# A change to a kernel

A Trainium2 kernel in raw Bass. Each change is traced through the code before it is run; then its result is given, and at the end why.

## The inputs

From the reference program:

~~~python
D_MODEL = 2048
BATCH = 1
SEQ = 256
DEPTH = 2
N_A_LAYERS = DEPTH // 2
N_B_LAYERS = DEPTH - N_A_LAYERS
HEAD_DIM = 128
N_HEADS = D_MODEL // HEAD_DIM
DILATED_GROUPS = ((128, 1), (512, 4), (2048, 16))
N_GROUPS = len(DILATED_GROUPS)
ATTN_BLOCK = 128
CONV_WIDTH = 31
D_FF = 4 * D_MODEL
PLE_DIM = 256
ROPE_THETA = 10000.0
LN_EPS = 1e-5
DEEPNORM_ALPHA = (2 * DEPTH) ** 0.25
DEEPNORM_BETA = (8 * DEPTH) ** -0.25
kernel_name = "yoco_conformer_dilated_hybrid"
_drawn_inputs = setup_inputs
def setup_inputs(seed: int = 0) -> dict:
    key = jax.random.key(seed)
    ks = jax.random.split(key, 24)
    f32 = jnp.float32
    D = D_MODEL
    def w(k, shape, fan_in, scale=1.0):
        return jax.random.normal(k, shape, f32) * (fan_in ** -0.5) * scale
    def gain(k, shape):
        return 1.0 + 0.02 * jax.random.normal(k, shape, f32)
    def bias(k, shape):
        return 0.02 * jax.random.normal(k, shape, f32)
    x = jax.random.normal(ks[0], (BATCH, SEQ, D), f32)
    p = jax.random.normal(ks[1], (DEPTH, BATCH, SEQ, PLE_DIM), f32)
    offsets = jax.random.randint(ks[2], (BATCH, 1), 0, 1024, dtype=jnp.int32)
    positions = (jnp.arange(SEQ, dtype=jnp.int32)[None, :] + offsets).astype(jnp.int32)
    w_k = w(ks[10], (D, D), D)
    w_v = w(ks[11], (D, D), D, DEEPNORM_BETA)
    w_kv = jnp.concatenate([w_k, w_v], axis=-1)
    return {
        "x": x,
        "p": p,
        "positions": positions,
        "conv_w_in": w(ks[3], (N_A_LAYERS, D, 2 * D), D),
        "conv_b_in": bias(ks[4], (N_A_LAYERS, 2 * D)),
        "conv_dw": w(ks[5], (N_A_LAYERS, CONV_WIDTH, 1, D), CONV_WIDTH),
        "conv_dw_b": bias(ks[6], (N_A_LAYERS, D)),
        "conv_ln_g": gain(ks[7], (N_A_LAYERS, D)),
        "conv_ln_b": bias(ks[8], (N_A_LAYERS, D)),
        "conv_w_out": w(ks[9], (N_A_LAYERS, D, D), D, DEEPNORM_BETA),
        "kv_ln_g": gain(ks[12], (D,)),
        "kv_ln_b": bias(ks[13], (D,)),
        "w_kv": w_kv,
        "attn_w_q": w(ks[14], (N_B_LAYERS, D, N_GROUPS * D), D),
        "attn_w_o": w(ks[15], (N_B_LAYERS, D, D), D, DEEPNORM_BETA),
        "ln1_g": gain(ks[16], (DEPTH, D)),
        "ln1_b": bias(ks[17], (DEPTH, D)),
        "mlp_up": w(ks[18], (DEPTH, D, D_FF), D),
        "mlp_down": w(ks[19], (DEPTH, D_FF, D), D_FF, DEEPNORM_BETA),
        "ln2_g": gain(ks[20], (DEPTH, D)),
        "ln2_b": bias(ks[21], (DEPTH, D)),
        "ple_proj": w(ks[22], (DEPTH, PLE_DIM, D), PLE_DIM),
        "ple_gate": w(ks[23], (DEPTH, D, D), D),
    }
def setup_inputs(seed=0):
    import zlib
    import numpy as np
    out = dict(_drawn_inputs(seed))
    spreads = {}
    factors = {'conv_b_in': 8.0,
     'conv_dw_b': 7.144,
     'conv_ln_g': 8.0,
     'conv_ln_b': 8.0,
     'kv_ln_g': 8.0,
     'kv_ln_b': 8.0}
    for name, (base, spread) in spreads.items():
        noise = np.random.default_rng([zlib.crc32(name.encode()), seed]).standard_normal(out[name].shape)
        drawn = base * np.exp(spread * noise) if base else spread * noise
        out[name] = __import__('jax').numpy.asarray(drawn.astype(out[name].dtype))
    for name, factor in factors.items():
        out[name] = (out[name] * factor).astype(out[name].dtype)
    return out
~~~

## The kernel

This version passes the check below. Parts that the changes do not touch are left out, as marked.

~~~python
from contextlib import ExitStack
import numpy as np
import concourse.bass as bass
from concourse import mybir
F32 = mybir.dt.float32
F32R = mybir.dt.float32r
BF16 = mybir.dt.bfloat16
I32 = mybir.dt.int32
ALU = mybir.AluOpType
ACT = mybir.ActivationFunctionType
P = 128
D = 2048
T = 256
TT = T // P
KT = D // P
F = 4 * D
COLS = 512
CHUNKS = D // COLS
PIECES = 8
KP = KT // PIECES
RAW = 4
TAPS = 31
PAD = TAPS - 1
HD = 128
HALF = HD // 2
HEADS = D // HD
HPU = COLS // HD
WINDOWS = ((128, 1), (512, 4), (2048, 16))
G = len(WINDOWS)
# ... lines 30 to 33 left out
SCALE = float(HD) ** -0.5
MASKED = -3.0e38
KEYS = (P, T)
PARAMS = TAPS + 3
UNITS = dict(conv=8, conv_out=4, mlp0=32, proj0=0, gate0=4, kv=8, q=12, attn_out=4, mlp1=32, proj1=0, gate1=4)
UNIT, QUARTER, GROUP, HIGH, ROWS = {}, {}, {}, {}, {}
_u = _q = 0
for _s, _n in UNITS.items():
    UNIT[_s], QUARTER[_s] = _u, _q
    _u += _n
    _q += 2 * _n if _n else 1
NORMS = ("conv_ln", "ln1_0", "ln2_0", "kv_ln", "ln1_1", "ln2_1")
ALL = TT * CHUNKS
_g = _h = _r = 0
for _s, _n in (("x", ALL), ("conv_ln", ALL), ("ln1_0", ALL), ("p0", TT), ("mlp0", 4 * ALL), ("ln2_0", ALL),
               ("gate0", ALL), ("kv_ln", ALL), ("k", ALL), ("o", ALL), ("ln1_1", ALL), ("p1", TT),
               ("mlp1", 4 * ALL), ("ln2_1", ALL)):
    GROUP[_s], HIGH[_s], ROWS[_s] = _g, _h, _r
    _g += _n
    _h += _n if _s != "k" else 0
    _r += _n if _s in NORMS else 0
def taken(u, t):
    return TT * u + t + 1
# ... lines 57 to 65 stand in the diff
class Count:
    def __init__(self, engine, sem):
        self.engine, self.sem, self.n, self.off = engine, sem, 0, 0
    def mark(self, instruction):
        instruction.then_inc(self.sem, 1)
        self.n += 1
        return self.n
    def wait(self, value):
        self.engine.wait_ge(self.sem, self.off + value)
    def link(self, instruction):
        self.wait(self.mark(instruction))
    def enter(self, i, by):
        self.off, self.by, self.at = i * by, by, self.n
    def leave(self, rounds):
        assert self.n - self.at == self.by, (self.n - self.at, self.by)
        self.off, self.n = 0, self.at + self.by * rounds
def trunk(nc, A, out):
    with ExitStack() as ctx:
# ... lines 84 to 93 left out
        SPLIT = KT * T * 4
# ... lines 95 to 98 left out
        a_hi = at("a_hi", [P, KT, T], F32R, r_a)
        a_lo = at("a_lo", [P, KT, T], F32R, r_a + SPLIT)
        o_tok = at("o_tok", [P, TT, D], F32, r_a)
        q_t = at("q_t", [P, G, HPU, T], F32, r_a + SPLIT)
        q_rot = at("q_rot", [P, TT, COLS], F32, r_a + SPLIT + G * HPU * T * 4)
        r_b = region(2 * SPLIT)
        b_hi = at("b_hi", [P, KT, T], F32R, r_b)
        b_lo = at("b_lo", [P, KT, T], F32R, r_b + SPLIT)
# ... lines 107 to 109 left out
        mask_f = at("mask_f", [P, G * sum(KEYS)], F32, r_b + SPLIT)
# ... lines 111 to 113 left out
        k_t = at("k_t", [P, HEADS, T], F32, r_g)
        r_v = region(TT * D * 4)
        v_tok = at("v_tok", [P, TT, D], F32, r_v)
# ... lines 117 to 124 left out
        r_s = region(2 * G * sum(KEYS) * 4)
        s_tok = at("s_tok", [P, TT, COLS], F32, r_s)
        p_hi = at("p_hi", [P, PLE // P, T], F32R, r_s + 4096)
        p_lo = at("p_lo", [P, PLE // P, T], F32R, r_s + 6144)
        silu = at("silu", [P, 2, 4, P], F32, r_s)
        u_pad = at("u_pad", [P, 2, PAD + T], F32, r_s)
        sig = at("sig", [P, 2, T], F32, r_s + 2304)
        c_copy = at("c_copy", [P, 2, T], F32, r_s + 4352)
        taps = at("taps", [P, 2, PARAMS], F32, r_s + 6400)
        soft = at("soft", [P, 2, G * sum(KEYS)], F32, r_s)
        mask = at("mask", [P, G * sum(KEYS)], BF16, region(G * sum(KEYS) * 2))
        ident = small("ident", [P, P])
        cos_t = small("cos_t", [P, TT, HALF])
        sin_t = small("sin_t", [P, TT, HALF])
        nsin_t = small("nsin_t", [P, TT, HALF])
        r_rot = region(COLS * 4)
        rot_tmp = at("rot_tmp", [P, COLS], F32, r_rot)
        p_tok = at("p_tok", [P, TT, PLE], F32, r_rot)
        stats = small("stats", [P, TT, 8, 6])
        mean_var = small("mean_var", [P, TT, 2])
        std = small("std", [P, TT])
        rstd = small("rstd", [P, TT])
        row_max = small("row_max", [P, 2, TT])
        neg_max = small("neg_max", [P, 2, TT])
        row_sum = small("row_sum", [P, 2, TT])
        row_inv = small("row_inv", [P, 2, TT])
        eps = small("eps", [P, 1])
        assert place["at"] <= nc.sbuf_top, (place["at"], nc.sbuf_top)
        bank = ctx.enter_context(nc.psum_tensor("bank", [P, 8, COLS], F32))
        def pair(n):
            return bank[:, 2 * (n % 2):2 * (n % 2) + 2, :]
        def group_out(g):
# ... lines 157 to 163 stand in the diff
        hi_done = sem("hi_done")
        lo_done = sem("lo_done")
        used = sem("used")
        first_done = sem("first_done")
        tile_free = sem("tile_free")
        x_landed = [sem(f"x_landed{i}") for i in range(CHUNKS)]
        const_landed = sem("const_landed")
        rows_landed = sem("rows_landed")
        p_landed = sem("p_landed")
        gain_landed = sem("gain_landed")
        params_turned = sem("params_turned")
        params_done = sem("params_done")
        angles_done = sem("angles_done")
        sines_done = sem("sines_done")
        mask_done = sem("mask_done")
        rows_ready = sem("rows_ready")
        group_done = sem("group_done")
        group_hi = sem("group_hi")
# ... lines 182 to 196 left out
        q_turned = sem("q_turned")
        q_copied = sem("q_copied")
        scores_done = sem("scores_done")
        soft_ready = sem("soft_ready")
        exp_done = sem("exp_done")
        prob_done = sem("prob_done")
        prob_turned = sem("prob_turned")
        prob_copied = sem("prob_copied")
        o_done = sem("o_done")
        o_stored = sem("o_stored")
# ... lines 207 to 226 left out
        def seen(t, g=0):
            return G * sum(KEYS[:t]) + g * KEYS[t]
        def prob_t(b):
            return soft[:, b, seen(1, 1):seen(1, 1) + sum(KEYS)]
        block = ctx.enter_context(nc.Block())
        @block.sync
        def _(sp):
            def piece(source, q, e, first=False):
                dst = raw[:, e % RAW, :, :]
                if source.shape[1] != KP:
                    dst = dst.rearrange("p k (h n) -> p (k h) n", h=2)
                if not first:
                    sp.wait_ge(lo_done, 4 * q + e - (RAW - 1))
                sp.dma_start(dst, source).then_inc(landed[e % RAW], 16)
# ... lines 241 to 257 left out
            def conv_piece(i, e, first=False):
                rows_ = slice(2 * KP * (e // 2), 2 * KP * (e // 2 + 1))
                piece(w_in[:, rows_, bass.ds(i * (COLS // 2) + e % 2 * D, COLS // 2)], 2 * i, e, first)
            for e in range(PIECES):
                conv_piece(0, e, first=e < RAW)
# ... lines 263 to 269 left out
            with sp.Fori(0, BLOCKS) as i:
                for g in range(G):
                    unit(w_q, QUARTER["q"] + 2 * g + 2 * G * i, g * D + i * COLS)
# ... lines 273 to 278 left out
        def _(pool):
            pool.dma_start(ident[:, :], A["consts"][:, 0:P]).then_inc(const_landed, 16)
# ... lines 281 to 287 left out
            def load_gains(k):
                for dst, row in zip((gain, shift), norm_rows[k]):
                    pool.dma_start(dst[:, :], row.partition_broadcast(P)).then_inc(gain_landed, 16)
# ... lines 291 to 301 left out
            for k in range(1, len(NORMS)):
                if k == NORMS.index("ln1_1"):
                    pool.wait_ge(soft_ready, HEADS)
# ... lines 305 to 309 left out
        def _(act):
            step = Count(act, act_step)
            def split_hi(q, e, turned, first=False):
                slot = (e + turned) % PIECES
                act.wait_ge(landed[e % RAW], 16 * (q + e // RAW) + 16)
                if not first:
                    act.wait_ge(used, 4 * q + e - (PIECES - 1))
                nc.scalar.activation(w_hi[:, slot, :, :], raw[:, e % RAW, :, :], ACT.Copy).then_inc(hi_done, 1)
# ... lines 318 to 320 left out
            def group_to_hi(g, t, dst, kt, off=0, blocks=4):
                act.wait_ge(group_done, off + g + 1)
                nc.scalar.activation(dst[:, kt:kt + blocks, tile(t)], group_out(g)[:, 0:blocks, :], ACT.Copy).then_inc(group_hi, 1)
# ... lines 324 to 326 left out
            def norm_to_hi(k, t):
                for c in range(CHUNKS):
                    g = GROUP[NORMS[k]] + CHUNKS * t + c
                    if k == 0:
# ... lines 331 to 334 left out
                        nc.scalar.activation(a_hi[:, 4 * c:4 * c + 4, tile(t)], silu[:, g % 2, :, :], ACT.Copy).then_inc(group_hi, 1)
                    else:
                        group_to_hi(g, t, a_hi, 4 * c)
                    if NORMS[k].startswith("ln1"):
                        nc.scalar.activation(x_tok[:, t, chunk(c)], x_tok[:, t, chunk(c)], ACT.Copy, scale=ALPHA).then_inc(scaled, 1)
# ... lines 340 to 352 left out
            for c in range(CHUNKS):
                for t in range(TT):
                    group_to_hi(GROUP["x"] + TT * c + t, t, a_hi, 4 * c)
                split_hi(0, 2 * c, 0, first=True)
                split_hi(0, 2 * c + 1, 0, first=True)
            act.wait_ge(const_landed, 64)
            nc.scalar.activation(mask[:, :], mask_f[:, :], ACT.Copy).then_inc(mask_done, 1)
# ... lines 360 to 362 left out
            def conv_store(j, half):
                act.wait_ge(conv_turned, j + 1)
                nc.scalar.activation(v_tok[:, :, bass.ds(j * T, T)], bank[:, 6 + half, :].rearrange("p (t n) -> p t n", t=TT),
                                     ACT.Copy).then_inc(conv_stored, 1)
            def conv_copy(j, half, first=False):
                act.wait_ge(conv_done, 2 * j + 2)
                if not first:
                    act.wait_ge(conv_turned, j)
                nc.scalar.activation(c_copy[:, :, :], bank[:, 4 + half, :].rearrange("p (k t) -> p k t", t=T),
                                     ACT.Copy).then_inc(conv_copied, 1)
            def conv_unit(j, q, half, first=False, store=True):
# ... lines 374 to 378 left out
                if not first:
                    act.wait_ge(tile_free, TT * j)
                for k in range(2):
                    nc.scalar.activation(sig[:, k, :], pair(half)[:, k, T:2 * T], ACT.Sigmoid,
# ... lines 383 to 385 left out
            conv_unit(0, 0, 0, first=True, store=False)
            conv_unit(1, 2, 1, store=False)
            conv_copy(0, 0, first=True)
# ... lines 389 to 392 left out
            last = UNITS["conv"] - 1
            conv_store(last - 1, 0)
            conv_copy(last, 1)
            conv_store(last, 1)
# ... lines 397 to 405 left out
            def sums_done(u, q, t):
                if t == 0:
                    act.wait_ge(first_done, u - UNIT["conv_out"] + 1)
                else:
                    act.wait_ge(used, 4 * q + 8)
            def project(layer):
                proj = f"proj{layer}"
                for c in range(CHUNKS):
                    act.wait_ge(used, 4 * QUARTER[proj] + c + 1)
                    nc.scalar.activation(v_tok[:, :, chunk(c)], pair(c), ACT.Copy).then_inc(proj_stored, 1)
                for e in range(4):
                    split_hi(QUARTER[proj] + 2, e, parity(proj))
            def mlp(layer):
                stage = f"mlp{layer}"
                def slab(s, first=False, last=False):
                    for c in range(2 * CHUNKS):
                        q, u = QUARTER[stage] + 2 * c + 16 * s, UNIT[stage] + c + 8 * s
# ... lines 423 to 425 left out
                        def rectify(t):
                            sums_done(u, q, t)
                            nc.scalar.activation(s_tok[:, t, :], pair(UNIT[stage] + c)[:, t, :], ACT.Relu).then_inc(relu_done, 1)
                        if c < CHUNKS:
                            rectify(0)
                        if last and c == 2 * CHUNKS - 1:
# ... lines 432 to 434 left out
                        if first and c == 0:
# ... lines 436 to 440 left out
                slab(0, first=True)
                with act.Fori(1, F // D - 1) as s:
                    slab(s)
                slab(F // D - 1, last=True)
            def ple(layer):
                gate = f"gate{layer}"
                for c in range(CHUNKS):
                    q, u = QUARTER[gate] + 2 * c, UNIT[gate] + c
# ... lines 449 to 451 left out
                    def gate_tile(t):
# ... lines 453 to 458 left out
                        nc.scalar.activation(s_tok[:, t, :], pair(u)[:, t, :], ACT.Sigmoid).then_inc(gate_done, 1)
                        act.wait_ge(x_new, n + 1)
                        if layer == 0:
                            nc.scalar.activation(x_tok[:, t, chunk(c)], s_tok[:, t, :], ACT.Copy).then_inc(x_kept, 1)
# ... lines 463 to 466 left out
                    if layer == 0 and c == CHUNKS - 1:
                        last_unit(NORMS.index("kv_ln"), q, parity(gate), evacuate=gate_tile, extra=lambda: to_b(c))
                        return
                    more = range(PIECES) if c < CHUNKS - 1 else ()
                    gate_tile(0)
                    splits(q, parity(gate), more[0:7])
                    gate_tile(1)
                    splits(q, parity(gate), more[7:8])
            add_units("conv_out", NORMS.index("ln1_0"))
            mlp(0)
            ple(0)
            plain_units("kv", UNITS["kv"])
            def exps(h):
                act.wait_ge(soft_ready, h + 1)
                for t in range(TT):
                    s = soft[:, h % 2, seen(t):seen(t, G)]
                    nc.scalar.activation(s, s, ACT.Exp, bias=neg_max[:, h % 2, t:t + 1],
# ... lines 484 to 494 stand in the diff
                    h = HPU * (i - 1)
                    if i and gap in SCORES:
                        exps(h + SCORES[gap])
                    if i and gap in TURN_P:
                        copy_probs(h + TURN_P[gap])
                    if i and gap in PV:
# ... lines 501 to 508 stand in the diff
                for c in range(CHUNKS):
                    group_to_hi(GROUP["o"] + CHUNKS * t + c, t, b_hi, 4 * c)
            add_units("attn_out", NORMS.index("ln1_1"))
            mlp(1)
            ple(1)
        @block.vector
        def _(dve):
            step = Count(dve, dve_step)
            link, mark = step.link, step.mark
            def split_lo(q, e, turned):
                slot = (e + turned) % PIECES
                dve.wait_ge(hi_done, 4 * q + e + 1)
                nc.vector.tensor_tensor(w_lo[:, slot, :, :], raw[:, e % RAW, :, :], w_hi[:, slot, :, :],
                                        ALU.subtract).then_inc(lo_done, 1)
            def splits(q, turned, pieces):
                for e in pieces:
                    split_lo(q + 2, e, turned)
# ... lines 526 to 531 left out
            def norm(k, t, parts, src, dst, with_lo=True):
# ... lines 533 to 537 left out
                def centre(c):
                    return mark(nc.vector.scalar_tensor_tensor(dst[:, t, chunk(c)], src[:, t, chunk(c)], mean_var[:, t, 0:1],
                                                               gain[:, chunk(c)], ALU.subtract, ALU.mult))
                centred = centre(0)
                for c in range(CHUNKS):
                    after = centre(c + 1) if c + 1 < CHUNKS else None
                    step.wait(centred)
                    nc.vector.scalar_tensor_tensor(dst[:, t, chunk(c)], dst[:, t, chunk(c)], rstd[:, t:t + 1],
# ... lines 546 to 553 left out
            def last_unit(k, q, turned, evacuate, src, dst, extra=lambda: None, beside=None):
                evacuate(0)
                norm(k, 0, CHUNKS, src, dst, with_lo=False)
# ... lines 557 to 562 left out
                norm(k, 1, CHUNKS, src, dst, with_lo=beside is None)
# ... lines 564 to 567 left out
            def sums_done(u, q, t):
                if t == 0:
                    dve.wait_ge(first_done, u - UNIT["conv_out"] + 1)
                else:
                    dve.wait_ge(used, 4 * q + 8)
            mark(nc.vector.memset(eps[:, :], EPS))
            mark(nc.vector.memset(u_pad[:, :, 0:PAD], 0.0))
# ... lines 575 to 578 left out
            link(nc.vector.tensor_copy(params[:, :, 0:TAPS], bank[:, 4, 0:KT * TAPS].rearrange("p (c w) -> p c w", w=TAPS)))
            for n, r in ((TAPS, 2), (TAPS + 1, 0), (TAPS + 2, 1)):
                last = nc.vector.tensor_copy(params[:, :, n], bank[:, 5, r * KT:(r + 1) * KT])
            last.then_inc(params_done, 1)
# ... lines 583 to 592 left out
            for dst, quarter in ((for_cos, 0.25), (for_sin, 0.0)):
                link(nc.vector.tensor_scalar(turns[:, :, :], angle[:, :, :], 1.0 / two_pi, quarter, ALU.mult, ALU.add))
                link(nc.vector.tensor_scalar(turns[:, :, :], turns[:, :, :], magic, magic, ALU.add, ALU.subtract))
                link(nc.vector.scalar_tensor_tensor(dst[:, :, :], turns[:, :, :], -part1, angle[:, :, :], ALU.mult, ALU.add))
                link(nc.vector.scalar_tensor_tensor(dst[:, :, :], turns[:, :, :], -part2, dst[:, :, :], ALU.mult, ALU.add))
                link(nc.vector.scalar_tensor_tensor(dst[:, :, :], turns[:, :, :], -part3, dst[:, :, :], ALU.mult, ALU.add))
                link(nc.vector.tensor_scalar(dst[:, :, :], dst[:, :, :], quarter * two_pi, pi, ALU.add, ALU.min))
                n = nc.vector.tensor_scalar(dst[:, :, :], dst[:, :, :], -pi, None, ALU.max)
# ... lines 601 to 605 left out
            def conv_stats(j):
                dve.wait_ge(conv_stored, j + 1)
                for t in range(TT):
                    mark(nc.vector.bn_stats(stats[:, t, bass.ds(j, 1), :], v_tok[:, t, bass.ds(j * T, T)]))
            def conv_unit(j, half, first=False, second=False):
                if not first:
                    dve.wait_ge(conv_done, 2 * j)
                link(nc.vector.tensor_copy(taps[:, :, :], params[:, bass.ds(2 * j, 2), :]))
                for k in range(2):
                    dve.wait_ge(sig_done, 2 * j + k + 1)
                    n = nc.vector.scalar_tensor_tensor(u_pad[:, k, PAD:PAD + T], pair(half)[:, k, 0:T],
                                                       taps[:, k, TAPS + 1:TAPS + 2], sig[:, k, :], ALU.add, ALU.mult)
                    n.then_inc(tile_free, 1)
                dve.wait_ge(tile_free, TT * j + 2)
                if not (first or second):
                    dve.wait_ge(conv_copied, j - 1)
                marks = [None, None]
                for w in range(TAPS):
                    for k in range(2):
                        acc = bank[:, 4 + half, k * T:(k + 1) * T]
                        u = u_pad[:, k, w:w + T]
# ... lines 627 to 631 left out
                        if w < TAPS - 1:
                            marks[k] = mark(n)
                        else:
                            n.then_inc(conv_done, 1)
            conv_unit(0, 0, first=True)
# ... lines 637 to 646 left out
            for t in range(TT):
                norm(0, t, UNITS["conv"], v_tok, v_tok)
            def add_units(stage, k):
                for c in range(CHUNKS):
                    u, q = UNIT[stage] + c, QUARTER[stage] + 2 * c
                    def add(t):
                        sums_done(u, q, t)
                        x = x_tok[:, t, chunk(c)]
                        nc.vector.scalar_tensor_tensor(x, x, ALPHA, pair(u)[:, t, :], ALU.mult, ALU.add).then_inc(tile_free, 1)
                        dve.wait_ge(tile_free, taken(u, t))
                        mark(nc.vector.bn_stats(stats[:, t, c, :], x))
# ... lines 658 to 668 left out
            def mlp(layer):
                stage = f"mlp{layer}"
                dve.wait_ge(scaled, ALL * (layer + 1))
                def slab(s, first=False, last=False):
                    for c in range(2 * CHUNKS):
                        q = QUARTER[stage] + 2 * c + 16 * s
                        u = UNIT[stage] + c + 8 * s
                        ps = pair(UNIT[stage] + c)
                        def up(t):
                            dve.wait_ge(relu_done, TT * (CHUNKS * (4 * layer + s) + c) + t + 1)
                            nc.vector.tensor_tensor(s_tok[:, t, :], s_tok[:, t, :], ps[:, t, :], ALU.mult).then_inc(tile_free, 1)
                        def down(t):
                            sums_done(u, q, t)
                            x = x_tok[:, t, chunk(c - CHUNKS)]
                            nc.vector.tensor_tensor(x, x, ps[:, t, :], ALU.add).then_inc(tile_free, 1)
                            if last:
                                dve.wait_ge(tile_free, taken(u, t))
                                mark(nc.vector.bn_stats(stats[:, t, c - CHUNKS, :], x))
# ... lines 687 to 689 left out
                        if last and c == 2 * CHUNKS - 1:
# ... lines 691 to 695 left out
                        if first and c == 0:
# ... lines 697 to 700 left out
                slab(0, first=True)
                with dve.Fori(1, F // D - 1) as s:
                    slab(s)
                slab(F // D - 1, last=True)
            def ple(layer):
                proj, gate = f"proj{layer}", f"gate{layer}"
                for c in range(CHUNKS):
                    q, u = QUARTER[gate] + 2 * c, UNIT[gate] + c
# ... lines 709 to 711 left out
                    def gate_tile(t):
                        dve.wait_ge(proj_stored, CHUNKS * layer + c + 1)
                        dve.wait_ge(gate_done, TT * (CHUNKS * layer + c) + t + 1)
                        nc.vector.tensor_tensor(s_tok[:, t, :], s_tok[:, t, :], v_tok[:, t, chunk(c)], ALU.mult).then_inc(tile_free, 1)
                        dve.wait_ge(tile_free, taken(u, t))
# ... lines 717 to 725 left out
                    if layer == 0 and c == CHUNKS - 1:
                        last_unit(NORMS.index("kv_ln"), q, parity(gate), gate_tile, x_tok, v_tok, extra=lambda: to_b(c))
# ... lines 728 to 733 left out
            def rotate(ps, dst, t):
                def halves(x):
                    return x.rearrange("p (h s f) -> p h s f", s=2, f=HALF)
                def table(x, n):
                    return x[:, t:t + 1, :].broadcast_to([P, n, HALF])
                mark(nc.vector.tensor_tensor(dst.rearrange("p (h f) -> p h f", f=HALF), ps.rearrange("p (h f) -> p h f", f=HALF),
                                             table(cos_t, 2 * HPU), ALU.mult))
                mark(nc.vector.tensor_tensor(halves(rot_tmp[:, :])[:, :, 0, :], halves(ps)[:, :, 1, :], table(nsin_t, HPU), ALU.mult))
                link(nc.vector.tensor_tensor(halves(rot_tmp[:, :])[:, :, 1, :], halves(ps)[:, :, 0, :], table(sin_t, HPU), ALU.mult))
                return nc.vector.tensor_tensor(dst, dst, rot_tmp[:, :], ALU.add)
            def keys_and_values():
                for c in range(2 * CHUNKS):
                    q, u = QUARTER["kv"] + 2 * c, UNIT["kv"] + c
                    if 1 <= c <= CHUNKS:
                        for t in range(TT):
                            n = TT * (c - 1) + t
                            dve.wait_ge(group_done, GROUP["k"] + n + 1)
                            nc.vector.tensor_copy(k_t[:, HPU * (c - 1):HPU * c, tile(t)], group_out(GROUP["k"] + n)).then_inc(group_free, 1)
                    def evacuate(t):
                        sums_done(u, q, t)
                        if c < CHUNKS:
                            rotate(pair(u)[:, t, :], s_tok[:, t, :], t).then_inc(tile_free, 1)
                            dve.wait_ge(tile_free, taken(u, t))
                        else:
                            nc.vector.tensor_copy(v_tok[:, t, chunk(c - CHUNKS)], pair(u)[:, t, :]).then_inc(tile_free, 1)
                    evacuate(0)
                    splits(q, parity("kv"), range(0, 7))
                    evacuate(1)
                    splits(q, parity("kv"), range(7, 8))
            dve.wait_ge(lo_done, 4 * QUARTER["conv_out"] + PIECES)
            add_units("conv_out", NORMS.index("ln1_0"))
            mlp(0)
            ple(0)
            keys_and_values()
            def masked_max(h):
# ... lines 769 to 777 stand in the diff
                nc.vector.tensor_scalar(neg_max[:, h % 2, :], row_max[:, h % 2, :], -1.0, None, ALU.mult).then_inc(soft_ready, 1)
            def add_groups(h):
                dve.wait_ge(exp_done, 2 * h + 2)
                mark(nc.vector.reciprocal(row_inv[:, h % 2, :], row_sum[:, h % 2, :]))
                part = [[soft[:, h % 2, seen(t, g):seen(t, g + 1)] for g in range(G)] for t in range(TT)]
                marks = [mark(nc.vector.tensor_tensor(part[t][0], part[t][0], part[t][1], ALU.add)) for t in range(TT)]
                for t in range(TT):
                    step.wait(marks[t])
                    n = nc.vector.tensor_tensor(part[t][0], part[t][0], part[t][2], ALU.add)
                n.then_inc(prob_done, 1)
            def copy_q(i, g, t):
# ... lines 789 to 821 stand in the diff
            add_units("attn_out", NORMS.index("ln1_1"))
            mlp(1)
            ple(1)
        @block.tensor
        def _(pe):
            def products(slot, hi, lo, kt, t, ps, first, last):
                for k in range(KP):
                    x_hi, x_lo = (x[:, kt + k, tile(t)] for x in (hi, lo))
                    for n, (x, w) in enumerate(((x_hi, w_hi), (x_hi, w_lo), (x_lo, w_hi))):
                        ins = nc.tensor.matmul(ps[:, t, :], x, w[:, slot, k, :], start=first and k == 0 and n == 0,
                                               stop=last and k == KP - 1 and n == 2)
                return ins
            def unit(q, u, turned, x, ps, ready=None, between=None, tiles_apart=True):
                order = [(t, e) for t in range(TT) for e in range(PIECES)]
                if not tiles_apart:
                    order.sort(key=lambda te: te[1])
                for t, e in order:
                    if between is not None:
                        between(t, e)
                    if e == 0:
                        pe.wait_ge(tile_free, taken(u - 2, t))
# ... lines 843 to 856 left out
            def turn_group(g, src, t, off=0, cols=0, blocks=4):
                if g >= 4:
                    pe.wait_ge(group_free, g - 3 + off)
                for k in range(blocks):
                    n = nc.tensor.transpose(group_out(g)[:, k, :], src[:, t, cols + k * P:cols + (k + 1) * P], ident[:, :])
                n.then_inc(group_done, 1)
            def turn_norm(name, t, c, src):
                n = CHUNKS * t + c
                pe.wait_ge(rows_ready, ROWS[name] + n + 1)
                turn_group(GROUP[name] + n, src, t, cols=c * COLS)
# ... lines 867 to 873 left out
            for c in range(CHUNKS):
                pe.wait_ge(x_landed[c], 16)
                for t in range(TT):
                    turn_group(GROUP["x"] + TT * c + t, x_tok, t, cols=c * COLS)
            def turn_params():
                pe.wait_ge(rows_landed, 48)
                pe.wait_ge(group_free, GROUP["x"] + ALL)
                for c in range(KT):
                    nc.tensor.transpose(bank[:, 4, c * TAPS:(c + 1) * TAPS], dw_rows[:, c * P:(c + 1) * P], ident[0:TAPS, 0:TAPS])
                nc.tensor.transpose(bank[:, 5, 0:3 * KT], bias_rows[:, :], ident[0:3 * KT, 0:3 * KT]).then_inc(params_turned, 1)
            def conv_turn(j, half):
                pe.wait_ge(conv_copied, j + 1)
                for t in range(TT):
                    for k in range(2):
                        n = nc.tensor.transpose(bank[:, 6 + half, t * T + k * P:t * T + (k + 1) * P], c_copy[:, k, t * P:(t + 1) * P], ident[:, :])
                n.then_inc(conv_turned, 1)
            def conv_unit(j, q, half, turn=None, first=False):
                if not first:
                    pe.wait_ge(tile_free, taken(j - 2, 1))
                for e in range(PIECES):
# ... lines 894 to 899 left out
                    for k in range(2 * KP):
                        kt = 2 * KP * (e // 2) + k
                        for b in range(2):
                            cols = slice(k % 2 * T + b * P, k % 2 * T + (b + 1) * P)
                            ws = [w[:, e, k // 2, cols] for w in (w_hi, w_lo)]
                            xs = [x[:, kt, :] for x in (a_hi, a_lo)]
                            for n, (w, x) in enumerate(((ws[0], xs[0]), (ws[1], xs[0]), (ws[0], xs[1]))):
                                ins = nc.tensor.matmul(pair(half)[:, b, side * T:(side + 1) * T], w, x,
# ... lines 908 to 910 left out
            conv_unit(0, 0, 0, turn=turn_params, first=True)
            conv_unit(1, 2, 1, first=True)
# ... lines 913 to 921 left out
            def add_units(stage, x, ready, between):
                def one(c, u, q, **more):
                    unit(q, u, parity(stage), x, pair(UNIT[stage] + c), **more)
                one(0, UNIT[stage], QUARTER[stage], ready=ready, between=between)
                one(1, UNIT[stage] + 1, QUARTER[stage] + 2)
                for c in range(2, CHUNKS):
                    one(c, UNIT[stage] + c, QUARTER[stage] + 2 * c)
            def mlp(layer):
# ... lines 930 to 937 left out
                def slab(s, first=False):
                    for c in range(2 * CHUNKS):
                        q, u = QUARTER[stage] + 2 * c + 16 * s, UNIT[stage] + c + 8 * s
                        def between(t, e):
                            if first and c == 0:
                                turn_p(t, e)
                            if (t, e) == (0, 2) and 1 <= c <= CHUNKS:
                                for n in range(TT):
                                    pe.wait_ge(tile_free, taken(u - 1, n))
                                    turn_group(GROUP[stage] + TT * (c - 1) + n, s_tok, n, off=ALL * s)
                        ready = None
                        if first and c == 0:
# ... lines 950 to 953 left out
                        unit(q, u, parity(stage), x, pair(UNIT[stage] + c), ready=ready, between=between)
                slab(0, first=True)
                with pe.Fori(1, F // D) as s:
                    slab(s)
            def ple(layer):
# ... lines 959 to 961 left out
                for c in range(CHUNKS):
                    if c < 2:
                        pe.wait_ge(tile_free, taken(UNIT[gate] - 2 + c, 1))
# ... lines 965 to 967 left out
                    for t in range(TT):
                        ins = products((c + parity(proj)) % PIECES, p_hi, p_lo, 0, t, pair(c), True, True)
                    ins.then_inc(used, 1)
                pe.wait_ge(proj_stored, CHUNKS * (layer + 1))
                for c in range(CHUNKS):
# ... lines 973 to 977 left out
                    unit(QUARTER[gate] + 2 * c, UNIT[gate] + c, parity(gate), (a_hi, a_lo), pair(UNIT[gate] + c),
# ... lines 979 to 982 left out
                for t in range(TT):
                    pe.wait_ge(x_new, TT * c + t + 1)
                    turn_group(GROUP["gate0"] + TT * c + t, s_tok, t)
            norm_first("conv_ln", v_tok)
            add_units("conv_out", (a_hi, a_lo), split_wait("conv_ln"), turn_second("conv_ln", v_tok, EAGER))
            mlp(0)
            ple(0)
            norm_first("kv_ln", v_tok)
            def kv_between(c):
                def between(t, e):
                    if c == 0:
                        turn_second("kv_ln", v_tok, SOON)(t, e)
                    if (t, e) == (0, 3) and 1 <= c <= CHUNKS:
                        for n in range(TT):
                            pe.wait_ge(tile_free, taken(UNIT["kv"] + c - 1, n))
                            turn_group(GROUP["k"] + TT * (c - 1) + n, s_tok, n)
                return between
# ... lines 1000 to 1036 stand in the diff
                if turned[0]:
                    pe.wait_ge(q_copied, turned[0])
                if probs:
                    pe.wait_ge(prob_copied, probs)
                for hh in range(HPU):
                    n = nc.tensor.transpose(bank[:, TURN, hh * P:(hh + 1) * P], q_rot[:, t, hh * HD:(hh + 1) * HD], ident[:, :])
                n.then_inc(q_turned, 1)
                turned[0] += 1
            def q_between(i, g):
                def between(t, e):
                    if t:
                        return
                    gap, h = g * PIECES + e, HPU * (i - 1)
                    if gap in TURN_Q and (i or gap > 3):
                        probs = h + sum(x < gap for x in TURN_P) if i else 0
                        turn_q(i - (gap <= 3), *TURN_Q[gap], probs)
                    if i and gap in SCORES:
                        scores(h + SCORES[gap])
                    if i and gap in TURN_P:
                        turn_probs(h + TURN_P[gap], turned[0])
                    if i and gap in PV:
                        outputs(h + PV[gap])
                return between
            for i in range(BLOCKS):
                for g in range(G):
# ... lines 1062 to 1072 stand in the diff
            for t in range(TT):
                for c in range(CHUNKS):
                    turn_group(GROUP["o"] + CHUNKS * t + c, o_tok, t, cols=c * COLS)
            add_units("attn_out", (b_hi, b_lo), split_wait("o"), None)
            mlp(1)
            ple(1)
_INS = ("x", "p", "positions", "conv_w_in", "conv_b_in", "conv_dw", "conv_dw_b", "conv_ln_g", "conv_ln_b",
        "conv_w_out", "kv_ln_g", "kv_ln_b", "w_kv", "attn_w_q", "attn_w_o", "ln1_g", "ln1_b", "mlp_up",
        "mlp_down", "ln2_g", "ln2_b", "ple_proj", "ple_gate")
def shape_constants():
    freq = 10000.0 ** (-np.arange(HALF, dtype=np.float32) * np.float32(2.0 / HD))
    parts = [np.eye(P), np.broadcast_to(freq, (P, HALF))]
    for t, keys in enumerate(KEYS):
        back = (t * P + np.arange(P))[:, None] - np.arange(keys)[None, :]
        for window, dilation in WINDOWS:
            inside = (back >= 0) & (back <= window) & (back % dilation == 0)
            parts.append(np.where(inside, 0.0, MASKED))
    return np.ascontiguousarray(np.concatenate(parts, axis=1).astype(np.float32))
def kernel(**inputs):
# ... lines 1092 to 1099 left out
    out = nc.dram_tensor("out", (1, T, D), F32, kind="ExternalOutput").ap()
# ... lines 1101 to 1103 left out
~~~

## The check

Each version is built for the chip and then run in the instruction-level simulator with its race detector on. The run must end, and the outputs must be finite and agree with the reference within bounds. A version can fail by a data race, a semaphore race, a deadlock, NaN or inf, wrong values, a read of memory that it has not written, or a refusal by the build. The simulator fills memory that was never written with NaN and refuses most reads of bytes that still belong to an earlier tile.

## Change 1, to the kernel above

~~~diff
--- before.py
+++ after.py
@@ -57,9 +57,10 @@
 SCORES = {4 + 4 * n: n for n in range(HPU)}
 TURN_P = {6 + 4 * n: n for n in range(HPU)}
 PV = {7 + 4 * n: n for n in range(HPU)}
+ROTATE = {0: (2, 0), 1: (2, 1), 10: (0, 0), 14: (0, 1), 18: (1, 0), 20: (1, 1)}
 TURN_Q = {2: (2, 0), 3: (2, 1), 17: (0, 0), 19: (0, 1), 21: (1, 0), 23: (1, 1)}
-ROTATE = {0: 2, 8: 0, 20: 1}
 BLOCKS = HEADS // HPU
+LAST = HEADS - HPU
 EAGER = ((0, 0), (0, 0), (0, 2), (0, 4))
 SOON = ((1, 0), (1, 0), (1, 2), (1, 4))
 LATER = ((0, 6), (0, 7), (1, 0), (1, 1))
@@ -157,7 +158,24 @@
             return bank[:, 4 + g % 4, :].rearrange("p (k t) -> p k t", t=P)
         def tile(t):
             return slice(t * P, (t + 1) * P)
-        S1, S0, TURN = 4, 6, 7
+        def first_bank(h):
+            return 0 if h > LAST and h % 2 else 4
+        def head_bank(h, n):
+            return bank[:, first_bank(h) + n, :]
+        def scores_1(h, g):
+            return head_bank(h, g // 2)[:, g % 2 * T:(g % 2 + 1) * T]
+        def all_scores(h, t):
+            first = first_bank(h)
+            if t == 0:
+                return bank[:, first + 2, 0:G * P]
+            return bank[:, first:first + 2, :].rearrange("p b n -> p (b n)")[:, 0:G * T]
+        def scores_0(h, g):
+            return head_bank(h, 2)[:, g * P:(g + 1) * P]
+        def output(h, t):
+            return head_bank(h, 1)[:, T + t * HD:T + (t + 1) * HD]
+        def turned_probs(h):
+            return head_bank(h, 3)
+        TURN = 7
         def sem(name):
             return ctx.enter_context(nc.semaphore(name))
         landed = [sem(f"landed{i}") for i in range(RAW)]
@@ -484,11 +502,11 @@
                                          accum_out=row_sum[:, h % 2, t:t + 1]).then_inc(exp_done, 1)
             def copy_probs(h):
                 act.wait_ge(prob_turned, h + 1)
-                nc.scalar.activation(prob_t(h % 2), bank[:, TURN, 0:sum(KEYS)], ACT.Copy).then_inc(prob_copied, 1)
+                nc.scalar.activation(prob_t(h % 2), turned_probs(h)[:, 0:sum(KEYS)], ACT.Copy).then_inc(prob_copied, 1)
             def store_o(h):
                 act.wait_ge(o_done, h + 1)
                 for t in range(TT):
-                    nc.scalar.activation(o_tok[:, t, h * HD:(h + 1) * HD], bank[:, S0, t * HD:(t + 1) * HD], ACT.Copy,
+                    nc.scalar.activation(o_tok[:, t, h * HD:(h + 1) * HD], output(h, t), ACT.Copy,
                                          scale=row_inv[:, h % 2, t:t + 1]).then_inc(o_stored, 1)
             for i in range(BLOCKS):
                 for gap in range(G * PIECES):
@@ -501,8 +519,10 @@
                         store_o(h + PV[gap])
                     q = QUARTER["q"] + 2 * (G * i + gap // PIECES)
                     split_hi(q + 2, gap % PIECES, parity("q"))
-            for h in range(HEADS - HPU, HEADS):
-                exps(h)
+            exps(LAST)
+            for h in range(LAST, HEADS):
+                if h + 1 < HEADS:
+                    exps(h + 1)
                 copy_probs(h)
                 store_o(h)
             for t in range(TT):
@@ -769,9 +789,8 @@
                 dve.wait_ge(scores_done, h + 1)
                 if h >= 2:
                     dve.wait_ge(o_done, h - 1)
-                for t, b in ((0, S0), (1, S1)):
-                    scores = bank[:, b:b + 2, :].rearrange("p b n -> p (b n)")[:, 0:G * KEYS[t]]
-                    mark(nc.vector.tensor_tensor_reduce(out=soft[:, h % 2, seen(t):seen(t, G)], in0=scores,
+                for t in range(TT):
+                    mark(nc.vector.tensor_tensor_reduce(out=soft[:, h % 2, seen(t):seen(t, G)], in0=all_scores(h, t),
                                                         in1=mask[:, seen(t):seen(t, G)], scale=SCALE, scalar=MASKED,
                                                         op0=ALU.add, op1=ALU.max, accum_out=row_max[:, h % 2, t:t + 1]))
                 step.wait(step.n)
@@ -789,33 +808,35 @@
                 dve.wait_ge(q_turned, TT * (G * i + g) + t + 1)
                 nc.vector.tensor_copy(q_t[:, g, :, t * P:(t + 1) * P],
                                       bank[:, TURN, :].rearrange("p (h t) -> p h t", t=P)).then_inc(q_copied, 1)
-            def rotate_q(i, g):
+            def rotate_q(i, g, t):
                 u = G * i + g
                 dve.wait_ge(used, 4 * (QUARTER["q"] + 2 * u) + 8)
                 if u:
-                    dve.wait_ge(q_turned, TT * u)
-                for t in range(TT):
-                    rotate(pair(UNIT["q"] + u)[:, t, :], q_rot[:, t, :], t).then_inc(tile_free, 1)
-                    dve.wait_ge(tile_free, taken(UNIT["q"] + u, t))
+                    dve.wait_ge(q_turned, TT * (u - 1) + t + 1)
+                rotate(pair(UNIT["q"] + u)[:, t, :], q_rot[:, t, :], t).then_inc(tile_free, 1)
+                dve.wait_ge(tile_free, taken(UNIT["q"] + u, t))
             for i in range(BLOCKS):
                 for gap in range(G * PIECES):
                     h = HPU * (i - 1)
-                    if gap in ROTATE and (i or gap):
-                        rotate_q(i - (gap == 0), ROTATE[gap])
                     if gap in TURN_Q and (i or gap > 3):
                         copy_q(i - (gap <= 3), *TURN_Q[gap])
+                    if gap in ROTATE and (i or gap > 3):
+                        rotate_q(i - (gap <= 3), *ROTATE[gap])
                     if i and gap in SCORES:
                         masked_max(h + SCORES[gap])
-                    if i and gap - 1 in SCORES:
-                        add_groups(h + SCORES[gap - 1])
+                        add_groups(h + SCORES[gap])
                     q = QUARTER["q"] + 2 * (G * i + gap // PIECES)
                     split_lo(q + 2, gap % PIECES, parity("q"))
-            rotate_q(BLOCKS - 1, G - 1)
-            copy_q(BLOCKS - 1, G - 1, 0)
-            copy_q(BLOCKS - 1, G - 1, 1)
-            for h in range(HEADS - HPU, HEADS):
-                masked_max(h)
+            for t in range(TT):
+                rotate_q(BLOCKS - 1, G - 1, t)
+            for t in range(TT):
+                copy_q(BLOCKS - 1, G - 1, t)
+            masked_max(LAST)
+            masked_max(LAST + 1)
+            for h in range(LAST, HEADS):
                 add_groups(h)
+                if h + 2 < HEADS:
+                    masked_max(h + 2)
             for t in range(TT):
                 for c in range(CHUNKS):
                     group_to_lo("o", CHUNKS * t + c, t, b_hi, b_lo, 4 * c)
@@ -1000,37 +1021,38 @@
             for c in range(2 * CHUNKS):
                 unit(QUARTER["kv"] + 2 * c, UNIT["kv"] + c, parity("kv"), (a_hi, a_lo), pair(UNIT["kv"] + c),
                      ready=split_wait("kv_ln") if c == 0 else None, between=kv_between(c))
+            def before(h):
+                return h if h <= LAST else h - 1
             def scores(h):
                 hh = h % HPU
                 if h % HPU == 0:
                     pe.wait_ge(q_copied, TT * G * (h // HPU + 1))
                 if h:
-                    pe.wait_ge(soft_ready, h)
-                    pe.wait_ge(o_stored, TT * h)
+                    pe.wait_ge(soft_ready, before(h))
+                    pe.wait_ge(o_stored, TT * before(h))
                 for g in range(G):
-                    nc.tensor.matmul(bank[:, S0, g * P:(g + 1) * P], q_t[:, g, hh, 0:P], k_t[:, h, 0:P], start=True, stop=True)
+                    nc.tensor.matmul(scores_0(h, g), q_t[:, g, hh, 0:P], k_t[:, h, 0:P], start=True, stop=True)
                 for g in range(G):
-                    n = nc.tensor.matmul(bank[:, S1 + g // 2, (g % 2) * T:(g % 2 + 1) * T], q_t[:, g, hh, P:T], k_t[:, h, :],
-                                         start=True, stop=True)
+                    n = nc.tensor.matmul(scores_1(h, g), q_t[:, g, hh, P:T], k_t[:, h, :], start=True, stop=True)
                 n.then_inc(scores_done, 1)
             def turn_probs(h, copied):
                 pe.wait_ge(prob_done, h + 1)
                 if copied:
                     pe.wait_ge(q_copied, copied)
                 if h:
-                    pe.wait_ge(prob_copied, h)
+                    pe.wait_ge(prob_copied, before(h))
+                dst = turned_probs(h)
                 part = [soft[:, h % 2, seen(t):seen(t, 1)] for t in range(TT)]
-                nc.tensor.transpose(bank[:, TURN, 0:P], part[0], ident[:, :])
-                nc.tensor.transpose(bank[:, TURN, P:2 * P], part[1][:, 0:P], ident[:, :])
-                nc.tensor.transpose(bank[:, TURN, 2 * P:3 * P], part[1][:, P:T], ident[:, :]).then_inc(prob_turned, 1)
+                nc.tensor.transpose(dst[:, 0:P], part[0], ident[:, :])
+                nc.tensor.transpose(dst[:, P:2 * P], part[1][:, 0:P], ident[:, :])
+                nc.tensor.transpose(dst[:, 2 * P:3 * P], part[1][:, P:T], ident[:, :]).then_inc(prob_turned, 1)
             def outputs(h):
                 pe.wait_ge(prob_copied, h + 1)
                 p_t = prob_t(h % 2)
                 cols = slice(h * HD, (h + 1) * HD)
-                nc.tensor.matmul(bank[:, S0, 0:HD], p_t[:, 0:P], v_tok[:, 0, cols], start=True, stop=True)
-                nc.tensor.matmul(bank[:, S0, HD:2 * HD], p_t[:, P:2 * P], v_tok[:, 0, cols], start=True, stop=False)
-                nc.tensor.matmul(bank[:, S0, HD:2 * HD], p_t[:, 2 * P:3 * P], v_tok[:, 1, cols], start=False, stop=True) \
-                  .then_inc(o_done, 1)
+                nc.tensor.matmul(output(h, 0), p_t[:, 0:P], v_tok[:, 0, cols], start=True, stop=True)
+                nc.tensor.matmul(output(h, 1), p_t[:, P:2 * P], v_tok[:, 0, cols], start=True, stop=False)
+                nc.tensor.matmul(output(h, 1), p_t[:, 2 * P:3 * P], v_tok[:, 1, cols], start=False, stop=True).then_inc(o_done, 1)
             turned = [0]
             def turn_q(i, g, t, probs):
                 pe.wait_ge(tile_free, taken(UNIT["q"] + G * i + g, t))
@@ -1062,11 +1084,12 @@
                     u = G * i + g
                     unit(QUARTER["q"] + 2 * u, UNIT["q"] + u, parity("q"), (b_hi, b_lo), pair(UNIT["q"] + u),
                          between=q_between(i, g), tiles_apart=False)
-            last = HEADS - HPU
-            turn_q(BLOCKS - 1, G - 1, 0, last)
-            turn_q(BLOCKS - 1, G - 1, 1, last)
-            for h in range(last, HEADS):
-                scores(h)
+            turn_q(BLOCKS - 1, G - 1, 0, LAST)
+            turn_q(BLOCKS - 1, G - 1, 1, LAST)
+            scores(LAST)
+            for h in range(LAST, HEADS):
+                if h + 1 < HEADS:
+                    scores(h + 1)
                 turn_probs(h, turned[0])
                 outputs(h)
             pe.wait_ge(o_stored, TT * HEADS)
~~~

### Trace

1. Hunks in order.
- H1: `ROTATE` becomes gap to (g, t): 0, 1, 10, 14, 18, 20; `LAST = 12`.
- H2: bank helpers. `first_bank` is 4, or 0 for heads 13 and 15. Tile-0 scores at first+2, tile-1 scores at first and first+1 columns 0:256, `output` at first+1 columns 256:512, probs at first+3.
- H3: ACT `copy_probs` and `store_o` use the helpers.
- H4: ACT tail issues `exps(h + 1)` before `copy_probs(h)`.
- H5: `masked_max` reads `all_scores`.
- H6: `rotate_q` per tile, waiting `q_turned >= TT * (u - 1) + t + 1`; copy before rotate; `add_groups` in the gap of `masked_max`; DVE tail runs two heads ahead.
- H7: PE waits use `before(h)`; helpers in `scores`, `turn_probs`, `outputs`.
- H8: PE tail issues `scores(h + 1)` before `turn_probs(h)`.

2. Shapes. `scores_1`: g=0 first[0:256], g=1 first[256:512], g=2 first+1[0:256], matching `all_scores(h, 1)` columns 0:768. `all_scores(h, 0)` is 384 columns of one bank. `output` is 128 columns at 256 or 384, inside one bank. In `outputs` the second matmul has `start=True` and the third accumulates on it with no other start between. Each DVE read has one PSUM input. No new buffer; every read range has a PE writer of the same head.

3. Heads 0 to 12, outputs in bank 5. Can `outputs(h)` collide with DVE's read of banks 4 to 5? It waits `prob_copied >= h + 1`, which follows `prob_turned`, `prob_done`, `exp_done` and `soft_ready`, and `soft_ready` comes after `step.wait(step.n)` on both reduces. Can `scores(h)` overwrite bank 5 under `store_o(h - 1)`? `o_stored >= 2h` prevents it, since `before(h) = h` up to 12.

4. `q_rot` in the main loop. Turn order is u, then t: count `2u + t + 1` after turn (u, t). The rotate of (u, t) overwrites `q_rot[:, t, :]`, last read by turn (u−1, t), count `2(u − 1) + t + 1`, which is the wait. For i=0: gap 10 rotates u0 t0 (no wait), gap 18 rotates u1 t0 needing 1 (PE gap 17), gap 20 needs 2 (gap 19). Gaps 0 and 1 of i=1 rotate u2, needing 3 and 4 (gaps 21, 23 of i=0). `turn_q` waits `tile_free >= taken(...)`; increments keep the order u, t.

5. Does the later rotate deadlock PE? `unit` waits `taken(u - 2, t)` at `e == 0`, with order (0,0), (1,0). Unit g=2 (gap 16) needs the g=0 rotates at DVE gaps 10 and 14. Unit g=0 of the next i needs gaps 18 and 20. Unit g=1 needs gaps 0 and 1. All are earlier gaps. `rotate_q` needs `used >= 4q + 8`: g=0 ends at gap 7, g=1 at 15, g=2 at 23, each before its rotate. ACT's `split_hi` at gap 4g'+e waits `used >= 4(q+2) + e − 7`, the same-gap piece of the current unit, unchanged. The `used` increments stand in lines left out.

6. `add_groups(h)` at gap 4 now precedes `split_lo` of gap 4. It waits `exp_done >= 2h + 2`; ACT issues `exps` at gap 4 before its `split_hi`, needing only `soft_ready` and earlier gaps. The split produced at gap 4 feeds the next unit, so PE does not need it now. `masked_max(h)` waits `o_done >= h − 1`, produced five gaps earlier. No cycle forms.

7. Tail orders.
PE: S12, S13, T12, O12, S14, T13, O13, S15, T14, O14, T15, O15.
DVE: M12, M13, A12, M14, A13, M15, A14, A15.
ACT: E12, E13, C12, W12, E14, C13, W13, E15, C14, W14, C15, W15.
S13 needs `soft_ready >= 12`, `o_stored >= 24`, met in the main loop. M12, M13, E12, E13, A12, T12, C12, O12, W12 follow. S14 needs `soft_ready >= 13`, `o_stored >= 26` (W12). M14 needs `scores_done >= 15`, `o_done >= 13`. E14 follows W12. A13 needs `exp_done >= 28`. T13 needs `prob_done >= 14`, `prob_copied >= 12`. C13 stands behind E14, which needs M14, already satisfiable. S15 needs `o_stored >= 28` (W13); M15 needs `o_done >= 14`. A14 needs 30, A15 needs 32. Everything drains.

8. Banks 0 to 3 for S13: are the q pairs released? S13 writes banks 0, 1, 2. PE has passed `turn_q(3, 2, 1, LAST)`, which waits `tile_free >= taken(UNIT["q"] + 11, 1)`; that increment sits on the last add of `rotate`, after the `link` covering the PSUM reads. Both pairs are free.

9. Two heads in flight use disjoint banks, 4 to 7 and 0 to 3. S14 over head 12: M12 is done (13), W12 is done (26). S15 over head 13: `soft_ready >= 14`, `o_stored >= 28`. T14 writes bank 7 after `prob_copied >= 13` (C12), and `q_copied >= 24` covers `copy_q`. T15 writes bank 3 after `prob_copied >= 14` (C13). T13's bank 3 is closed by step 8.

10. SBUF slots `h % 2`. M14 overwrites `soft[:, 0]`, holding `prob_t` of head 12, read by O12: `o_done >= 13` closes it. `neg_max[:, 0]` was read by E12, which precedes O12 through the chain. A14 rewrites `row_inv[:, 0]`, read by W12: A14 follows E14, M14, S14, and S14 waited `o_stored >= 26`. E14 rewrites `row_sum[:, 0]`, read by the reciprocal in A12; M14 waits its own `step.n`, which counts that mark, before `soft_ready`. Head 15 mirrors this with 28. In W(h) the read of `row_inv` follows `prob_done`, raised two instructions later behind a `step.wait` on later marks, as the in-order counts imply.

11. After the tail. `pe.wait_ge(o_stored, TT * HEADS)` = 32 precedes the `o` turns in banks 4 to 7 and the `attn_out` units in banks 0 to 3, so W15 (bank 1) is done; C15 (bank 3) precedes O15 through `prob_copied >= 16`. Does `o_tok` clash with `q_t`? It occupies the first `SPLIT` bytes (16384), `q_t` starts at `SPLIT`. The Pool wait `soft_ready >= HEADS` still means M15 is done.

12. Can any semaphore value be met by different increments? Each of `scores_done`, `soft_ready`, `exp_done`, `prob_done`, `prob_turned`, `prob_copied`, `o_done`, `o_stored` has one producing engine, incrementing in head order in step 7; totals are 16 or 32 as before. In `turn_q`, `probs` counts `TURN_P` gaps below the gap, and those tables are untouched; `copied = turned[0]` still matches `copy_q` in the same gaps.

13. Weighing. No wait cycle and no unordered access follows from the printed lines. The riskiest new access is S13 writing banks 0 to 2 straight after the last q unit, closed by `pe.wait_ge(tile_free, taken(UNIT["q"] + G * i + g, t))` in `turn_q`; next is S14 over bank 5, closed by `pe.wait_ge(o_stored, TT * before(h))`. The version is expected to pass.

Verdict before the run: it passes the check (chance of passing: 85 in 100).

### Result

The version passed the check.

## Why change 1 passed

A near version failed with a data race:

~~~text
PsumBankConflict: PSUM bank conflict (core 0): PE WRITE(bank) and the earlier Activation READ(bank) both use PSUM bank 5, partitions 0-31, and nothing orders them: the earlier instruction is Activation instruction #693 and engine PE is only synchronized with Activation instructions through #690.
Prior Instruction I-3767 : ACT Activation out=[dt.float32@o_tok_54_set+2048:[[4096, 128], [1, 128]]] in=[dt.float32@bank_set+2944:[[4096, 128], [1, 128]], 0, dt.float32@row_inv_98_set+1:[[4, 128], [1, 1]], 0] func=ActivationFunctionType.Copy  update:S[o_stored]++1
[cut]
~~~

From that version to this one:

~~~diff
--- before.py
+++ after.py
@@ -1022,4 +1022,6 @@
                 unit(QUARTER["kv"] + 2 * c, UNIT["kv"] + c, parity("kv"), (a_hi, a_lo), pair(UNIT["kv"] + c),
                      ready=split_wait("kv_ln") if c == 0 else None, between=kv_between(c))
+            def before(h):
+                return h if h <= LAST else h - 1
             def scores(h):
                 hh = h % HPU
@@ -1027,5 +1029,6 @@
                     pe.wait_ge(q_copied, TT * G * (h // HPU + 1))
                 if h:
-                    pe.wait_ge(soft_ready, h if h <= LAST else h - 1)
+                    pe.wait_ge(soft_ready, before(h))
+                    pe.wait_ge(o_stored, TT * before(h))
                 for g in range(G):
                     nc.tensor.matmul(scores_0(h, g), q_t[:, g, hh, 0:P], k_t[:, h, 0:P], start=True, stop=True)
@@ -1038,5 +1041,5 @@
                     pe.wait_ge(q_copied, copied)
                 if h:
-                    pe.wait_ge(prob_copied, h if h <= LAST else h - 1)
+                    pe.wait_ge(prob_copied, before(h))
                 dst = turned_probs(h)
                 part = [soft[:, h % 2, seen(t):seen(t, 1)] for t in range(TT)]
@@ -1046,6 +1049,4 @@
             def outputs(h):
                 pe.wait_ge(prob_copied, h + 1)
-                if h:
-                    pe.wait_ge(o_stored, TT * (h if h <= LAST else h - 1))
                 p_t = prob_t(h % 2)
                 cols = slice(h * HD, (h + 1) * HD)
~~~

The weak place is bank 5. The change moves `output(h, t)` to `head_bank(h, 1)[:, T + t * HD:T + (t + 1) * HD]`, columns 256:512, while `scores_1(h, 2)` writes columns 0:256 of the same bank. The deciding rule is in the Trainium skill, "PSUM — Partial Sum Buffer": two engines on one bank and quadrant collide even on disjoint columns, so the guard goes by bank. The message agrees with it.

The guard is `pe.wait_ge(o_stored, TT * before(h))` in `scores`. Head 1 waits for 2, both copies of `store_o(0)`. Head 14 waits for 26 (head 12 stored) and head 15 for 28 (head 13, bank 1).

The near version had this wait in `outputs` instead, leaving `scores` with `soft_ready`, which covers only the vector reads. I-3767 reads `bank_set+2944`, which is 5 × 512 + 384, `output(0, 1)`. It writes `o_tok` at 2048 (t = 1, head 0) and scales by `row_inv` element 1, so it is the second copy of `store_o(0)`. The PE instruction is cut from the message; by the printed code it is the g = 2 matmul of `scores(1)` at gap 8, the only PE write to bank 5 between `outputs(0)` at gap 7 and the wait in `outputs(1)`. `outputs(h)` needs no such wait of its own, since it follows `scores(h)` on PE. On the chip: not run.

The trace in hindsight. Step 3 decided it, closing bank 5 with `o_stored >= 2h`; the columns are disjoint, so the hazard is a bank conflict rather than the "overwrite" it names. Step 13 ranked this wait second and cited head 14; the near version failed against head 0's store.

False steps:
- Step 5, "gap 4g'+e": `PIECES` is 8, so the gap is 8g'+e.
- Step 6, "five gaps earlier": true for heads at gaps 12 and 16; from head 4 on, heads at gaps 4 and 8 see 13 (gap 15 to the next block's 4).
- Step 10, "two instructions later": `prob_done` is raised four instructions after the reciprocal.

Step 5 rested on the left-out `used` increments; the pass settles that doubt in the simulator.

To carry over. When a change packs a new PSUM result into spare columns of a bank that another result uses, check that every PE write to that bank waits for the other engine's reads of the bank, not only the write to the same columns.
